# A change to a kernel

A Trainium2 kernel in raw Bass. Each change is traced through the code before it is run; then its result is given, and at the end why.

## The inputs

From the reference program:

~~~python
D_MODEL = 2048
BATCH = 1
SEQ = 256
DEPTH = 2
PLE_DIM = 256
POOL_EXPAND = 2
E_POOL = POOL_EXPAND * D_MODEL
POOL_WINDOWS = (2, 4, 8, 16)
N_POOL_GROUPS = len(POOL_WINDOWS)
G_POOL = E_POOL // N_POOL_GROUPS
N_HEADS = D_MODEL // 128
Q_RANK = 512
KV_RANK = 512
NOPE_DIM = 128
ROPE_DIM = 64
V_DIM = 128
QK_DIM = NOPE_DIM + ROPE_DIM
E_MLA = N_HEADS * V_DIM
ROPE_THETA = 10000.0
Q_BLOCK = 128
SM_SCALE = QK_DIM ** -0.5
NEG_INF = -1e30
EPS = 1e-6
N_POOL_LAYERS = (DEPTH + 1) // 2
N_MLA_LAYERS = DEPTH // 2
MLA_IN_DIM = Q_RANK + KV_RANK + ROPE_DIM + E_MLA
DEPTH_2 = 1
MEM_LEN = 256
HEAD_DIM = 64
A_WIDTH = 3 * D_MODEL // 8
A_HEADS = A_WIDTH // HEAD_DIM
A_PATTERNS = ((128, 1), (512, 4), (2048, 16))
B_WIDTH = D_MODEL // 4
B_HEADS = B_WIDTH // HEAD_DIM
BLOCK_Q = 128
C_HEADS = 4
C_VW = 3 * D_MODEL // 8
C_DV = C_VW // C_HEADS
C_DK = C_DV // 2
C_KW = C_HEADS * C_DK
C_GATE_RANK = 16
C_GATE_TAU = 16.0
C_CHUNK = 64
MIX_WIDTH = A_WIDTH + B_WIDTH + C_VW
def setup_inputs(seed=0):
    out = dict(first_inputs(seed))
    for name, value in second_inputs(seed + 1).items():
        if name != "x":
            out[name + "_2"] = value
    return out
def setup_inputs(seed=0):
    import zlib
    import numpy as np
    out = dict(_drawn_inputs(seed))
    spreads = {}
    factors = {'pool_scale': 2.949,
     'mla_q_norm': 4.87,
     'mla_kv_norm': 3.716,
     'ple_norm': 8.0,
     'mem_norm_2': 8.0,
     'f_bias_2': 64.0,
     'c_gate_b_2': 7.554,
     'c_norm_2': 5.779,
     'norm_cross_2': 8.0,
     'conv_b_2': 38.233,
     'norm_ffn_2': 8.0}
    for name, (base, spread) in spreads.items():
        noise = np.random.default_rng([zlib.crc32(name.encode()), seed]).standard_normal(out[name].shape)
        drawn = base * np.exp(spread * noise) if base else spread * noise
        out[name] = __import__('jax').numpy.asarray(drawn.astype(out[name].dtype))
    for name, factor in factors.items():
        out[name] = (out[name] * factor).astype(out[name].dtype)
    return out
~~~

## The kernel

This version passes the check below. Parts that the changes do not touch are left out, as marked.

~~~python
import math
from contextlib import ExitStack, contextmanager
import numpy as np
import concourse.bass as bass
from concourse import mybir
F32, F32R, I32 = mybir.dt.float32, mybir.dt.float32r, mybir.dt.int32
ACT = mybir.ActivationFunctionType
ALU = mybir.AluOpType
AXX = mybir.AxisListType.X
D = 2048
T = 256
KT = D // 128
NCH = D // 512
# ... lines 14 to 20 left out
A_H, B_H, C_H, C_DK, C_DV = 12, 8, 4, 96, 192
# ... lines 22 to 33 left out
MASKED = -1e30
RAW, RING, LEAD = 8, 4, 3
LINEARS = [("pool", 160, 24), ("pool_out", 64, 4), ("proj0", 4, 4), ("gate0", 32, 4), ("mla_in", 49, 7), ("uq", 12, 6),
# ... lines 37 to 39 left out
CHUNKS_END = {n: sum(c for _, _, c in LINEARS[:k + 1]) for k, (n, _, _) in enumerate(LINEARS)}
TOTAL_UNITS = UNITS_END["down"]
GAIN_TILES = [
    [("pre0", 16), ("pre1", 16), ("ple0", 16), ("ple1", 16), ("pool_scale", 32), ("q_norm", 4), ("kv_norm", 4), ("mix", 16)],
    [("cross", 16), ("ffn", 16), ("mem", 16), ("conv_b", 43)],
    [("conv_w0", 43), ("conv_w1", 43)],
    [("conv_w2", 43)],
]
GAIN = {name: 128 * t + sum(n for _, n in tile[:k]) for t, tile in enumerate(GAIN_TILES) for k, (name, _) in enumerate(tile)}
def shape_constants():
    s, t = np.arange(128)[:, None], np.arange(256)[None, :]
    ident = np.eye(128, dtype=np.float32)
# ... lines 52 to 59 left out
    causal = np.where(s + 128 - t >= 0, 0.0, MASKED).astype(np.float32)
# ... lines 61 to 90 left out
    def at(self, name, k=0):
        v = self.n.get(name, 0) + k
        return self.reg * self.per[name] + v if self.reg is not None and self.per.get(name) else v
    def add(self, name, k=1):
        self.n[name] = self.n.get(name, 0) + k
    @contextmanager
    def loop(self, reg, turns, **per):
        begin = dict(self.n)
        self.reg, self.per = reg, per
        yield
        got = {k: v - begin.get(k, 0) for k, v in self.n.items() if v != begin.get(k, 0)}
        assert got == {k: v for k, v in per.items() if v}, f"loop counts {got}, said {per}"
        for k, v in got.items():
            self.n[k] = begin.get(k, 0) + turns * v
        self.reg, self.per = None, {}
def units_of(nkt, width=512):
# ... lines 107 to 110 left out
def build(nc, a, out):
# ... lines 112 to 114 left out
    def S(name):
        if name not in sems:
            sems[name] = ctx.enter_context(nc.semaphore(name))
        return sems[name]
    base = (nc.sbuf_base + 63) // 64 * 64
    limit = nc.sbuf_usable_end
    def at(name, off, shape, dt=F32):
        size = int(np.prod(shape[1:])) * 4
        assert base + off + size <= limit, (name, base + off + size - limit)
        return nc.alloc_sbuf_tensor_at(name, shape, dt, offset=base + off)[:]
# ... lines 125 to 133 left out
    ident = fixed("identity", [128, 128])
    gain = fixed("gain_columns", [128, 512])
    causal = fixed("causal_mask", [128, 256])
    junk = fixed("junk", [128, 512])
    sums = fixed("square_sums", [128, 16, 2, 4])
    ms = fixed("mean_square", [128, 16, 2])
    rt = fixed("root", [128, 16, 2])
    rstd = fixed("rstd", [128, 16, 2])
# ... lines 142 to 144 left out
    def arena(name, off, shape, dt=F32):
        return at(name, A0 + off, shape, dt)
    xh = arena("x_hi", 0, [128, KT, T], F32R)
    xl = arena("x_lo", 16384, [128, KT, T], F32R)
    rows = arena("gain_rows", 32768, [128, 4, 128])
# ... lines 150 to 158 left out
    outt = arena("mixer_out", 65536, [128, 2, D])
# ... lines 160 to 168 stand in the diff
    gm = arena("mla_gate", 42496, [128, 2, D])
# ... lines 170 to 179 left out
    posi = arena("positions", 112640, [128, 2], I32)
    posf = arena("positions_f", 112672, [128, 2])
    freqs = arena("rope_freq", 112704, [128, 32])
# ... lines 183 to 190 left out
    LG_ = [arena(f"logits{j}", 7680 * j + 5632, [128, 512]) for j in range(4)]
# ... lines 192 to 195 left out
    KVM = 115456 - 512
    memt = arena("mem_tokens", 32768, [128, 2, D])
    kvm = arena("mem_kv", KVM, [128, 2, 1024])
    z = arena("z", 32768, [128, 2, Z_W])
    relb = arena("rel_bias", 82112, [128, A_H, T])
    mix = arena("mixed", 94400, [128, 2, D])
# ... lines 202 to 228 left out
    osq = arena("gla_squares", 32768 + 4 * Z_W, [128, 2, C_H, C_DV])
# ... lines 230 to 238 stand in the diff
    fout = arena("final_out", 8192, [128, 2, D])
    ps = ctx.enter_context(nc.psum_tensor("ps", [128, 8, 512], F32))[:]
    def MM(s, tt):
        return ps[:, 2 * s + tt, :]
    def TB(b):
        return ps[:, 4 + b, :]
# ... lines 245 to 257 left out
    def tokens(ap):
        return ap.rearrange("(t p) n -> p t n", p=128)
    UNITS_POOL = 4 * 8 + 2 * 4
    WB = len(WINDOWS)
    def products(eng, linear, more=0):
        eng.wait_ge(S("w_used"), UNITS_END[linear] + RING + more)
    def evacuated(eng, linear):
# ... lines 265 to 270 stand in the diff
    def gated(eng, n, chunks=4):
        eng.wait_ge(S("gated"), 2 + 4 * n + chunks)
# ... lines 273 to 278 stand in the diff
        t = Tally()
        def unit(src, kts, width):
            slot = t.n.get("unit", 0) % RAW
            sp.wait_ge(S("w_lo"), t.at("unit", 1))
            if t.reg is not None:
                sp.sem_inc(S("units_begun"), 1)
            n = len(kts) * width
            dst = raw[:, slot, 0:n].rearrange("p (k n) -> p k n", n=width)
            sp.dma_start(dst, src).then_inc(S(f"raw_full{slot}"), 16)
            t.add("unit")
        def chunk(w, nkt, col, width=512):
            for kts in units_of(nkt, width):
# ... lines 291 to 313 stand in the diff
                    chunk(w_pool, KT, g * 1024 + (half * E_POOL + c * 512))
# ... lines 315 to 318 left out
        with sp.Fori(0, 2) as g, t.loop(g, 2, unit=32):
            for c in range(2):
                chunk(w_pout, 32, g * 1024 + c * 512)
        def columns(w, col=0):
            with sp.Fori(0, 2) as g, t.loop(g, 2, unit=16):
                for c in range(2):
                    chunk(w, KT, g * 1024 + (c * 512 + col))
        def layer_end(n):
            for c in range(NCH):
                chunk(w_proj[n], 2, c * 512)
            columns(w_gate[n])
# ... lines 330 to 336 left out
        with sp.Fori(0, 2) as g, t.loop(g, 2, unit=8):
# ... lines 338 to 343 left out
        with sp.Fori(0, 6) as g, t.loop(g, 6, unit=16):
# ... lines 345 to 351 left out
        with sp.Fori(0, 10) as g, t.loop(g, 10, unit=16):
# ... lines 353 to 364 left out
    def _(pe):
        t = Tally()
        pe.sem_inc(S("w_used"), RING)
# ... lines 368 to 373 left out
        def to_bank(src, f0, tiles=2):
            b = take_bank()
            for k in range(tiles):
                for tt in range(2):
                    f = f0 + k * 128
                    last = pe.transpose(TB(b)[:, k * 256 + tt * 128:k * 256 + tt * 128 + 128], src[:, tt, f:f + 128], ident)
            last.then_inc(S("t_full"), 1)
        def xpose(src, nkt, ready=None):
            for g in range(nkt // 2):
                if ready:
                    ready(g)
                to_bank(src, g * 256)
        def last_banks(n):
            total = t.n["bank"]
            def ready(k):
                if k % 2 == 0:
                    g = total - n + k // 2
                    pe.wait_ge(S(f"t_free{g % 4}"), g // 4 + 2)
            return ready
        def chunk(xhi, xlo, nkt, width=512, ready=None):
# ... lines 394 to 396 left out
            for kts in units:
# ... lines 398 to 410 left out
                last.then_inc(S("w_used"), 1)
                t.add("unit")
# ... lines 413 to 424 stand in the diff
            last = pe.transpose(TB(b)[:, n * 128:n * 128 + r], rows[0:r, n, :], ident[0:r, 0:r])
        last.then_inc(S("t_full"), 1)
        pe.wait_ge(S("h_in"), 32)
        xpose(h, KT)
        pe.wait_ge(S("band_in"), 16)
        ready = last_banks(8)
        with pe.Fori(0, WB) as g, t.loop(g, WB, unit=UNITS_POOL, chunk=6, set0=3, set1=3, bank=8, bank0=2, bank1=2,
                                         bank2=2, bank3=2):
# ... lines 433 to 448 left out
            for b in range(4):
                pe.wait_ge(S(f"t_free{b}"), t.at(f"bank{b}", 1))
            before = []
# ... lines 452 to 454 left out
            for c in range(2):
# ... lines 456 to 476 stand in the diff
        for tt in range(2):
            last = pe.transpose(TB(b)[0:64, tt * 128:tt * 128 + 128], kpe[:, tt, :], ident)
        last.then_inc(S("t_full"), 1)
# ... lines 480 to 485 left out
        with pe.Fori(0, 2) as g, t.loop(g, 2, unit=8, chunk=4, set0=2, set1=2):
            for c in range(4):
                chunk(klh, kll, 4, ready=ready_kv if c == 0 else None)
        def attention(name, heads, d, dv, v_src, keys0=128, pe_part=False, forget=False):
# ... lines 490 to 531 left out
                t.add("at", 4)
# ... lines 533 to 549 stand in the diff
        b = take_bank()
        pe.matmul(TB(b)[0:A_H, 0:384], reltab, relone, start=True, stop=True).then_inc(S("t_full"), 1)
        b = take_bank()
        for tt in range(2):
            last = pe.transpose(TB(b)[0:16, tt * 128:tt * 128 + 128], z[:, tt, Z_GL:Z_GL + 16], ident)
        last.then_inc(S("t_full"), 1)
        banks_read(pe, t)
        for tt in range(2):
# ... lines 558 to 589 left out
        for tt in range(2):
# ... lines 591 to 608 left out
        for hd in range(C_H):
            v0, v1 = (z[:, tt, Z_VC + hd * C_DV:Z_VC + (hd + 1) * C_DV] for tt in range(2))
            pe.matmul(ps[:, hd, 0:C_DV], gat[:, 0, hd, :], v0, start=True, stop=True)
            pe.matmul(ps[:, hd, C_DV:2 * C_DV], gat[:, 2, hd, :], v0, start=True, stop=False)
# ... lines 613 to 644 stand in the diff
    @block.scalar
    def _(act):
        t = Tally()
        def hi(k):
            for _ in range(k):
                u = t.n.get("unit", 0)
                if t.reg is not None or u < TOTAL_UNITS:
                    slot = u % RAW
                    full = 16 * (u // RAW + 1)
                    act.wait_ge(S(f"raw_full{slot}"), t.reg * (t.per["unit"] * 16 // RAW) + full if t.reg is not None else full)
                    act.wait_ge(S("w_used"), t.at("unit", 1))
                    act.activation(w_hi[:, u % RING, :], raw[:, slot, :], ACT.Copy).then_inc(S("w_hi"), 1)
                t.add("unit")
        def chunk(units):
            hi(units)
            s = t.n.get("chunk", 0) % 2
            t.add("chunk")
            act.wait_ge(S("w_used"), t.at("unit", RING - LEAD))
            return s
        def skip(units):
            hi(units)
            t.add("chunk")
        def xpose_hi(dst, nkt, g0=None):
# ... lines 668 to 678 left out
        def square(src, dst, scale=1.0):
            if t.n.get("junk"):
                act.wait_ge(S("junk_written"), t.at("junk"))
            act.activation(junk, src, ACT.Square, scale=scale, accum_out=dst).then_inc(S("junk_written"), 1)
            t.add("junk")
        def squares(src, slot):
            for tt in range(2):
                for c in range(NCH):
# ... lines 687 to 692 stand in the diff
        def read_out(s, dst, func=ACT.Copy, scale=None, width=512):
# ... lines 694 to 700 stand in the diff
            last = act.activation(gain[:, n * 128:n * 128 + r], TB(0)[:, n * 128:n * 128 + r], ACT.Copy)
        last.then_inc(S("t_free0"), 1)
# ... lines 703 to 710 stand in the diff
        act.wait_ge(S("rstd0"), 1)
        with act.Fori(0, WB) as g, t.loop(g, WB, unit=UNITS_POOL, chunk=6, bank=8):
# ... lines 713 to 720 left out
            for c in range(2):
                for k2 in range(2):
                    b = t.n["bank"] % 4
                    act.wait_ge(S("t_full"), t.at("bank", 1))
                    for k in range(2):
                        f = c * 4 + 2 * k2 + k
                        last = act.activation(y32[:, bass.ds(g * 8 + f, 1), :].rearrange("p o n -> p (o n)"),
                                              TB(b)[:, k * 256:k * 256 + 256], ACT.Copy,
                                              scale=gain[:, bass.ds(g * 8 + (GAIN["pool_scale"] + f), 1)])
                    last.then_inc(S(f"t_free{b}"), 1)
                    t.add("bank")
        banks_read(act, t)
# ... lines 733 to 768 stand in the diff
        read_out(chunk(1), lambda tt: kpe[:, tt, :], scale=3, width=64)
        with act.Fori(0, 2) as g, t.loop(g, 2, unit=16, chunk=2):
# ... lines 771 to 784 left out
        with act.Fori(0, 2) as g, t.loop(g, 2, unit=8, chunk=4):
            for c in range(4):
                read_out(chunk(2), lambda tt: kv[:, tt, bass.ds(g * 2048 + c * 512, 512)], scale=5)
        def attention(heads, d, keys0=128, pe_part=False):
            nk = keys0 + 256
            with act.Fori(0, heads // 4) as i, t.loop(i, heads // 4, at=4):
# ... lines 791 to 801 left out
                for j in range(4):
                    act.wait_ge(S("at_PT"), t.at("at", 1 + j))
                    act.activation(PTS[j].rearrange("p k n -> p (k n)")[:, 0:nk], TB(j)[:, 0:nk], ACT.Copy).then_inc(S("at_PTE"), 1)
# ... lines 805 to 826 stand in the diff
        act.activation(relrow, TB(b)[0:A_H, 0:384], ACT.Copy).then_inc(S(f"t_free{b}"), 1)
        t.add("bank")
        act.wait_ge(S("ones_set"), 2)
        act.wait_ge(S("t_full"), t.at("bank", 1))
        b = t.n["bank"] % 4
        act.activation(glt[0:16, :], TB(b)[0:16, 0:256], ACT.Copy).then_inc(S(f"t_free{b}"), 1)
# ... lines 833 to 841 left out
        act.activation(la, la, ACT.Exp, scale=-1.0).then_inc(S("gate_exp"), 1)
# ... lines 843 to 876 left out
        for tt in range(2):
# ... lines 878 to 880 left out
# ... lines 881 to 919 stand in the diff
            skip(len(units_of(FKT)))
# ... lines 921 to 924 left out
    def _(dve):
# ... lines 926 to 929 left out
        dve.sem_inc(S("gated"), 2)
        dve.sem_inc(S("at_done"), 4)
        dve.sem_inc(S("at_PTE"), 4)
        def link(ins):
            ins.then_inc(S("dve_chain"), 1)
            t.add("chain")
            dve.wait_ge(S("dve_chain"), t.at("chain"))
        def lo(k):
            for _ in range(k):
                u = t.n.get("unit", 0)
                if t.reg is not None or u < TOTAL_UNITS:
                    dve.wait_ge(S("w_hi"), t.at("unit", 1))
                    dve.tensor_tensor(w_lo[:, u % RING, :], raw[:, u % RAW, :], w_hi[:, u % RING, :].bitcast(F32), ALU.subtract)\
                       .then_inc(S("w_lo"), 1)
                t.add("unit")
        def chunk(units):
            lo(units)
            s = t.n.get("chunk", 0) % 2
            t.add("chunk")
            dve.wait_ge(S("w_used"), t.at("unit", RING - LEAD))
            return s
        def skip(units):
            lo(units)
            t.add("chunk")
        def xpose_lo(dst, hi_part, nkt, g0=None):
            for g in range(nkt // 2):
# ... lines 956 to 961 left out
                else:
                    for k in range(2):
                        c = g0 + 2 * g + k
                        last = dve.scalar_tensor_tensor(dst[:, 2 * g + k, :], TB(b)[:, k * 256:k * 256 + 256], gain[:, c:c + 1],
                                                        hi_part[:, 2 * g + k, :].bitcast(F32), ALU.mult, ALU.subtract)
# ... lines 967 to 972 stand in the diff
        def inverse(slot):
            dve.wait_ge(S(f"root{slot}"), 1)
            dve.reciprocal(rstd[:, slot, :], rt[:, slot, :]).then_inc(S(f"rstd{slot}"), 1)
            dve.wait_ge(S(f"rstd{slot}"), 1)
        def norm(slot, width=D):
            dve.wait_ge(S(f"sums{slot}"), 1)
            mean(slot, width)
            inverse(slot)
        dve.wait_ge(S("pos_in"), 32)
        link(dve.tensor_copy(posf, posi))
        for tt in range(2):
            last = dve.tensor_scalar(ang[:, tt, :], freqs, posf[:, tt:tt + 1], None, ALU.mult)
# ... lines 985 to 992 left out
        link(dve.tensor_scalar(red, red, -2 * math.pi, math.pi / 2, ALU.mult, ALU.add))
        link(dve.tensor_tensor(red, red, ang, ALU.add))
        dve.tensor_scalar(red, red, PI, -PI, ALU.min, ALU.max).then_inc(S("rope_reduced"), 1)
        dve.tensor_scalar(ang, ang, PI, -PI, ALU.min, ALU.max).then_inc(S("rope_reduced"), 1)
# ... lines 997 to 1004 stand in the diff
            xpose_lo(pll, plh, 8)
# ... lines 1006 to 1019 left out
        def columns(turns=2, units=8):
            with dve.Fori(0, turns) as g, t.loop(g, turns, unit=2 * units, chunk=2):
                for c in range(2):
                    skip(units)
        def layer_end(n, slot, mixer):
            evacuated(dve, mixer)
# ... lines 1026 to 1032 stand in the diff
                                                    ALU.mult, ALU.mult)
                link(last)
# ... lines 1035 to 1063 stand in the diff
        evacuated(dve, "mla_in")
# ... lines 1065 to 1076 left out
        last = rope(kpe[:, :, 0:32], kpe[:, :, 32:64], rc_cos, rc_sin, [x[:, :, 0, :] for x in (ra, rb, rc_, rd)])
# ... lines 1078 to 1083 left out
        with dve.Fori(0, 2) as g, t.loop(g, 2, unit=8, chunk=4):
# ... lines 1085 to 1088 left out
        for tt in range(2):
# ... lines 1090 to 1095 left out
        def attention(heads, dv, scale, mask, put, keys0=128):
# ... lines 1097 to 1118 left out
        def gated_into(q, hd, src, r):
            g = gm[:, q, bass.ds(hd * VD, VD)]
# ... lines 1121 to 1138 stand in the diff
        dve.wait_ge(S("hyb_in"), 16 * 7)
        t.add("bank", 2)
        for tt in range(2):
            dve.tensor_tensor(lx[:, tt, C_KW:C_KW + B_H], z[:, tt, Z_FL:Z_FL + B_H], fbias, ALU.add)
        for tt in range(2):
            dve.wait_ge(S("t_full"), t.at("bank", 1))
# ... lines 1145 to 1162 left out
        def attn_part(tt, lv, first=False):
# ... lines 1164 to 1174 left out
        for tt in range(2):
# ... lines 1176 to 1185 left out
        for tt in range(2):
# ... lines 1187 to 1195 left out
        link(dve.tensor_tensor(oc8, oc8, cnb.unsqueeze(1).broadcast_to([128, 8, C_DV]), ALU.mult))
# ... lines 1197 to 1227 stand in the diff
            dve.wait_ge(S("t_full"), t.at("bank", 2))
# ... lines 1229 to 1267 stand in the diff
        dve.wait_ge(S("final_gain_in"), 16)
        for tt in range(2):
# ... lines 1270 to 1272 left out
    def _(pool):
# ... lines 1274 to 1283 left out
                t.add("at", 4)
# ... lines 1285 to 1295 stand in the diff
        products(pool, "z")
# ... lines 1297 to 1343 left out
~~~

## The check

Each version is built for the chip and then run in the instruction-level simulator with its race detector on. The run must end, and the outputs must be finite and agree with the reference within bounds. A version can fail by a data race, a semaphore race, a deadlock, NaN or inf, wrong values, a read of memory that it has not written, or a refusal by the build. The simulator fills memory that was never written with NaN and refuses most reads of bytes that still belong to an earlier tile. The race detector takes semaphore waits and drains, with what follows from them, as order. Queue order serves between TensorE's matmuls and transposes, except in the row-tile case below; on another engine it does not order a compute instruction's write after an earlier compute instruction's read, whatever the distance. It also counts as data races, when nothing orders them, two engines on one PSUM bank and 32-partition quadrant, reads included; two matmuls from different row tiles of one tiling mode into one bank and quadrant; and two Pool instructions in which different Q7 cores both read or both write the same 16 partitions, the cores being counted from each operand's start partition. A wait on an engine's compute instruction covers its earlier compute instructions. Most reads of SBUF or PSUM bytes last written under another tensor's name are refused, padding included.

## Change 1, to the kernel above

~~~diff
--- before.py
+++ after.py
@@ -160,9 +160,9 @@
     proj = arena("ple_proj", 81920, [128, 2, D])
     pgain = arena("post_gain", 98304, [128, D])
     sig = arena("ple_gate", 106496, [128, 2, 2, 512])
-    ptok = arena("ple_tokens", 114688, [128, 2, 256])
-    ph = arena("ple_hi", 116736, [128, 2, T], F32R)
-    pl = arena("ple_lo", 118784, [128, 2, T], F32R)
+    ptok = arena("ple_tokens", 116736, [128, 2, 256])
+    ph = arena("ple_hi", 118784, [128, 2, T], F32R)
+    pl = arena("ple_lo", 120832, [128, 2, T], F32R)
     lat = arena("latents", 32768, [128, 2, 1024])
     kpe = arena("k_pe", 40960, [128, 2, 64])
     kpt = arena("k_pe_T", 41472, [64, T])
@@ -230,9 +230,9 @@
     cqt = arena("cross_q", 32768, [128, 2, 512])
     cot = arena("cross_out", 36864, [128, 2, 512])
     fy = arena("ffn_y", 32768, [128, FKT, T])
-    fgs = arena("ffn_gate", 76800, [128, 2, 512])
-    fvs = arena("ffn_val", 80896, [128, 2, 512])
-    fcv = arena("ffn_conv", 84992, [128, 4, T])
+    fgs = arena("ffn_gate", 108544, [128, 2, 512])
+    fvs = arena("ffn_val", 112640, [128, 2, 512])
+    fcv = arena("ffn_conv", 116736, [128, 4, T])
     fyl = arena("ffn_y_lo", 32768, [128, FKT, T], F32R)
     fyh = arena("ffn_y_hi", 76800, [128, FKT, T], F32R)
     fgain = arena("final_gain", 0, [128, D])
@@ -265,6 +265,9 @@
         for back in (2, 1):
             c = CHUNKS_END[linear] - back
             eng.wait_ge(S(f"mm_free{c % 2}"), c // 2 + 2)
+    def chunk_out(eng, linear, c):
+        n = CHUNKS_END[linear] - 4 + c
+        eng.wait_ge(S(f"mm_free{n % 2}"), n // 2 + 2)
     def banks_read(eng, t):
         for b in range(4):
             eng.wait_ge(S(f"t_free{b}"), (t.n["bank"] - b + 3) // 4 + 1)
@@ -273,6 +276,17 @@
     AT = {"mla": 0, "a": 16, "b": 28, "cross": 36, "end": 40}
     def heads_done(eng, before):
         eng.wait_ge(S("at_done"), AT[before] + 4)
+    vectors = {"pre0": a["pre_norm"][0], "pre1": a["pre_norm"][1], "ple0": a["ple_norm"][0], "ple1": a["ple_norm"][1],
+               "pool_scale": a["pool_scale"][0], "q_norm": a["mla_q_norm"][0], "kv_norm": a["mla_kv_norm"][0],
+               "mix": a["norm_mix_2"][0], "cross": a["norm_cross_2"][0], "ffn": a["norm_ffn_2"][0],
+               "mem": a["mem_norm_2"], "conv_b": a["conv_b_2"][0], "conv_w0": a["conv_w_2"][0, 0],
+               "conv_w1": a["conv_w_2"][0, 1], "conv_w2": a["conv_w_2"][0, 2]}
+    def load_gains(eng, tiles, sem):
+        for n in tiles:
+            at_row = 0
+            for name, r in GAIN_TILES[n]:
+                eng.dma_start(rows[at_row:at_row + r, n, :], vectors[name].rearrange("(r c) -> r c", c=128)).then_inc(S(sem), 16)
+                at_row += r
     block = ctx.enter_context(nc.Block())
     @block.sync
     def _(sp):
@@ -291,23 +305,9 @@
                 unit(w[:, kts[0]:kts[-1] + 1, bass.ds(col, width)], kts, width)
         def load(dst, src, sem):
             sp.dma_start(dst, src).then_inc(S(sem), 16)
-        load(ident, a["c_ident"], "ident_in")
         for tt in range(2):
             load(h[:, tt, :], a["x"][0, tt * 128:(tt + 1) * 128, :], "h_in")
-        vectors = {"pre0": a["pre_norm"][0], "pre1": a["pre_norm"][1], "ple0": a["ple_norm"][0], "ple1": a["ple_norm"][1],
-                   "pool_scale": a["pool_scale"][0], "q_norm": a["mla_q_norm"][0], "kv_norm": a["mla_kv_norm"][0],
-                   "mix": a["norm_mix_2"][0], "cross": a["norm_cross_2"][0], "ffn": a["norm_ffn_2"][0],
-                   "mem": a["mem_norm_2"], "conv_b": a["conv_b_2"][0], "conv_w0": a["conv_w_2"][0, 0],
-                   "conv_w1": a["conv_w_2"][0, 1], "conv_w2": a["conv_w_2"][0, 2]}
-        for n, tile in enumerate(GAIN_TILES):
-            at_row = 0
-            for name, r in tile:
-                load(rows[at_row:at_row + r, n, :], vectors[name].rearrange("(r c) -> r c", c=128), "rows_in")
-                at_row += r
-        load(posi, a["positions"].rearrange("o (t p) -> p (o t)", p=128), "pos_in")
-        load(freqs, a["c_freq"].broadcast_to([128, 32]), "pos_in")
         load(band.rearrange("p w n -> p (w n)"), a["c_band"], "band_in")
-        load(causal, a["c_causal"], "causal_in")
         with sp.Fori(0, WB) as g, t.loop(g, WB, unit=UNITS_POOL):
             for half in range(2):
                 for c in range(2):
@@ -413,12 +413,32 @@
             t.add("chunk")
             t.add(f"set{s}")
             return s
+        def first_chunk(src, source_ready=None):
+            first = t.n["bank"]
+            def turn(g):
+                if source_ready:
+                    source_ready(g)
+                to_bank(src, g * 256)
+            def ready(k):
+                if k % 2 == 0:
+                    if k // 2 + 3 < KT // 2:
+                        turn(k // 2 + 3)
+                    n = first + k // 2
+                    pe.wait_ge(S(f"t_free{n % 4}"), n // 4 + 2)
+            for g in range(3):
+                turn(g)
+            chunk(xh, xl, KT, ready=ready)
+        def linear(src, source_ready=None):
+            first_chunk(src, source_ready)
+            for _ in range(3):
+                chunk(xh, xl, KT)
         def columns(xhi=xh, xlo=xl, nkt=KT, turns=2, ready=None):
             with pe.Fori(0, turns) as g, t.loop(g, turns, unit=2 * len(units_of(nkt)), chunk=2, set0=1, set1=1):
                 for c in range(2):
                     chunk(xhi, xlo, nkt, ready=ready if c == 0 else None)
         pe.wait_ge(S("ident_in"), 16)
-        pe.wait_ge(S("rows_in"), 16 * sum(len(x) for x in GAIN_TILES))
+        pe.wait_ge(S("rows_in0"), 16 * len(GAIN_TILES[0]))
+        pe.wait_ge(S("rows_in1"), 16 * sum(len(x) for x in GAIN_TILES[1:]))
         b = take_bank()
         for n, tile in enumerate(GAIN_TILES):
             r = sum(x for _, x in tile)
@@ -456,21 +476,18 @@
                 pe.wait_ge(S(before[c][0]), before[c][1])
                 for k2 in range(2):
                     to_bank(mxs[:, c, :, :], k2 * 256)
+        pe.wait_ge(S("ple_in0"), 16)
+        xpose(ptok, 2)
+        ready_ple = last_banks(1)
         columns(yh, yl, 32, ready=lambda k: pe.wait_ge(S("y_lo"), k // 8 + 1) if k % 8 == 0 else None)
-        def layer_end(n):
-            pe.wait_ge(S(f"ple_in{n}"), 16)
-            xpose(ptok, 2)
-            ready = last_banks(1)
+        def layer_end(n, ready_ple):
             for c in range(NCH):
-                chunk(ph, pl, 2, ready=ready if c == 0 else None)
-            xpose(h, KT, lambda g: pe.wait_ge(S(f"h_post{n}"), g // 2 + 1))
-            columns(ready=last_banks(8))
-        layer_end(0)
-        gated(pe, 0)
-        xpose(h, KT)
-        ready = last_banks(8)
-        for n, width in enumerate((512, 512, 64)):
-            chunk(xh, xl, KT, width, ready if n == 0 else None)
+                chunk(ph, pl, 2, ready=ready_ple if c == 0 else None)
+            linear(h, lambda g: pe.wait_ge(S(f"h_post{n}"), g // 2 + 1))
+        layer_end(0, ready_ple)
+        first_chunk(h, lambda g: gated(pe, 0, g // 2 + 1))
+        chunk(xh, xl, KT)
+        chunk(xh, xl, KT, 64)
         columns()
         pe.wait_ge(S("k_roped"), 1)
         b = take_bank()
@@ -533,17 +550,17 @@
             pe.wait_ge(S("at_done"), t.at("at", 4))
         pe.wait_ge(S("mla_ready"), 1)
         attention("mla", HEADS, 128, VD, lambda kb, hd: kv[:, kb, bass.ds(hd * 256 + 128, 128)], pe_part=True)
-        xpose(gm, KT)
-        columns(ready=last_banks(8))
-        layer_end(1)
+        pe.wait_ge(S("ple_in1"), 16)
+        xpose(ptok, 2)
+        ready_ple = last_banks(1)
+        linear(gm)
+        layer_end(1, ready_ple)
         pe.wait_ge(S("mem_in"), 16)
-        xpose(memt, KT)
-        ready = last_banks(8)
-        for c in range(2):
-            chunk(xh, xl, KT, ready=ready if c == 0 else None)
-        gated(pe, 1)
-        xpose(h, KT)
-        columns(turns=6, ready=last_banks(8))
+        first_chunk(memt)
+        chunk(xh, xl, KT)
+        first_chunk(h, lambda g: gated(pe, 1, g // 2 + 1))
+        chunk(xh, xl, KT)
+        columns(turns=5)
         chunk(xh, xl, KT, 24)
         evacuated(pe, "z")
         pe.wait_ge(S("hyb_in"), 16 * 7)
@@ -613,32 +630,35 @@
             last = pe.matmul(ps[:, hd, C_DV:2 * C_DV], gat[:, 1, hd, :], v1, start=False, stop=True)
         last.then_inc(S("gla_o"), 1)
         pe.wait_ge(S("mix_ready"), 1)
-        xpose(mix, KT)
-        columns(ready=last_banks(8))
-        evacuated(pe, "out2")
-        xpose(h, KT)
-        chunk(xh, xl, KT, ready=last_banks(8))
+        linear(mix)
+        first_chunk(h, lambda g: chunk_out(pe, "out2", g // 2))
         evacuated(pe, "cq")
         attention("cross", 4, 128, 128, lambda kb, hd: kvm[:, kb, bass.ds(hd * 128 + 512, 128)], keys0=256)
         xpose(cot, 4)
         ready = last_banks(2)
         for c in range(NCH):
             chunk(xh, xl, 4, ready=ready if c == 0 else None)
-        evacuated(pe, "co")
-        xpose(h, KT)
-        def up_pair(width, ready=None):
-            before = []
-            for r in (ready, None):
-                s = chunk(xh, xl, KT, width, r)
-                before.append((f"mm_free{s}", t.at(f"set{s}", 1)))
-            for n, src in enumerate((fgs, fvs)):
-                pe.wait_ge(S(before[n][0]), before[n][1])
-                for k2 in range(2):
-                    to_bank(src, k2 * 256, min(2, width // 128 - 2 * k2))
-        ready = last_banks(8)
-        with pe.Fori(0, 10) as g, t.loop(g, 10, unit=16, chunk=2, set0=1, set1=1, bank=4, bank0=1, bank1=1, bank2=1, bank3=1):
-            up_pair(512, ready)
-        up_pair(384)
+        first_chunk(h, lambda g: chunk_out(pe, "co", g // 2))
+        def to_features(src, width, s, v):
+            pe.wait_ge(S(f"mm_free{s}"), v)
+            for k2 in range(2):
+                to_bank(src, k2 * 256, min(2, width // 128 - 2 * k2))
+        def gate_out(width):
+            s = t.n["chunk"] % 2
+            to_features(fgs, width, s, t.at(f"set{s}", 1))
+        def up_turn(width, next_width):
+            chunk(xh, xl, KT, width)
+            gate_out(width)
+            chunk(xh, xl, KT, next_width)
+            s = t.n["chunk"] % 2
+            to_features(fvs, width, s, t.at(f"set{s}", 1))
+        with pe.Fori(0, 9) as g, t.loop(g, 9, unit=16, chunk=2, set0=1, set1=1, bank=4, bank0=1, bank1=1, bank2=1, bank3=1):
+            up_turn(512, 512)
+        up_turn(512, 384)
+        chunk(xh, xl, KT, 384)
+        gate_out(384)
+        s = (t.n["chunk"] - 1) % 2
+        to_features(fvs, 384, s, t.at(f"set{s}", 1))
         for c in range(NCH):
             chunk(fyh, fyl, FKT, ready=lambda k: pe.wait_ge(S("fy_lo"), k // 8 + 1) if k % 8 == 0 and c == 0 else None)
         assert t.n["unit"] == TOTAL_UNITS and t.n["chunk"] == CHUNKS_END["down"], t.n
@@ -687,6 +707,23 @@
                     square(src[:, tt, c * 512:(c + 1) * 512], sums[:, slot, tt, c:c + 1])
             act.wait_ge(S("junk_written"), t.at("junk"))
             act.sem_inc(S(f"sums{slot}"), 1)
+        def first_chunk(g0=None, src=None, slot=None):
+            for g in range(KT // 2):
+                xpose_hi(xh[:, 2 * g:2 * g + 2, :], 2, None if g0 is None else g0 + 2 * g)
+                hi(1)
+                if src is not None:
+                    c, tt = g // 2, g % 2
+                    square(src[:, tt, c * 512:(c + 1) * 512], sums[:, slot, tt, c:c + 1])
+            if src is not None:
+                act.wait_ge(S("junk_written"), t.at("junk"))
+                act.sem_inc(S(f"sums{slot}"), 1)
+                root(slot)
+            s = t.n["chunk"] % 2
+            t.add("chunk")
+            act.wait_ge(S("w_used"), t.at("unit", RING - LEAD))
+            if src is not None:
+                act.wait_ge(S(f"rstd{slot}"), 1)
+            return s
         def root(slot):
             act.wait_ge(S(f"mean_square{slot}"), 1)
             act.activation(rt[:, slot, :], ms[:, slot, :], ACT.Sqrt).then_inc(S(f"root{slot}"), 1)
@@ -694,7 +731,12 @@
             for tt in range(2):
                 last = act.activation(dst(tt), MM(s, tt)[:, 0:width], func, scale=1.0 if scale is None else rstd[:, scale, tt:tt + 1])
             last.then_inc(S(f"mm_free{s}"), 1)
+        act.dma_start(ident, a["c_ident"]).then_inc(S("ident_in"), 16)
+        load_gains(act, (0,), "rows_in0")
         hi(LEAD)
+        act.wait_ge(S("h_in"), 32)
+        squares(h, 0)
+        root(0)
         act.wait_ge(S("t_full"), 1)
         for n, tile in enumerate(GAIN_TILES):
             r = sum(x for _, x in tile)
@@ -703,8 +745,6 @@
         t.add("bank")
         act.wait_ge(S("t_free0"), 2)
         xpose_hi(xh, KT, GAIN["pre0"])
-        squares(h, 0)
-        root(0)
         act.wait_ge(S("rope_reduced"), 2)
         act.activation(rc_sin, ang, ACT.Sin)
         act.activation(rc_cos, red, ACT.Sin).then_inc(S("rope_tables"), 1)
@@ -733,36 +773,24 @@
         products(act, "pool")
         for n in range(4):
             act.activation(yh[:, 8 * n:8 * n + 8, :], y32[:, 8 * n:8 * n + 8, :], ACT.Copy).then_inc(S("y_hi"), 1)
-        def mixer_out(units, slot):
-            with act.Fori(0, 2) as g, t.loop(g, 2, unit=2 * units, chunk=2, junk=4):
-                for c in range(2):
-                    s = chunk(units)
-                    for tt in range(2):
-                        square(MM(s, tt), sums[:, slot, tt, bass.ds(g * 2 + c, 1)])
-                    read_out(s, lambda tt: outt[:, tt, bass.ds(g * 1024 + c * 512, 512)])
+        def mixer_chunk(s, slot, c):
+            for tt in range(2):
+                square(MM(s, tt), sums[:, slot, tt, c:c + 1])
+            read_out(s, lambda tt: outt[:, tt, c * 512:(c + 1) * 512])
         def layer_end(n, slot):
             root(slot)
-            xpose_hi(ph, 2)
             for c in range(NCH):
                 read_out(chunk(1), lambda tt: proj[:, tt, c * 512:(c + 1) * 512])
-            xpose_hi(xh, KT, GAIN[f"ple{n}"])
-            squares(h, slot + 1)
-            root(slot + 1)
-            act.wait_ge(S(f"rstd{slot + 1}"), 1)
-            with act.Fori(0, 2) as g, t.loop(g, 2, unit=16, chunk=2, gated=2):
-                for c in range(2):
-                    s = chunk(8)
-                    act.wait_ge(S("gated"), t.at("gated", 1))
-                    t.add("gated")
-                    read_out(s, lambda tt: sig[:, c, tt, :], ACT.Sigmoid, scale=slot + 1)
-        mixer_out(16, 1)
+            for c in range(NCH):
+                s = first_chunk(GAIN[f"ple{n}"], h, slot + 1) if c == 0 else chunk(8)
+                act.wait_ge(S("gated"), 4 * n + c + 1)
+                read_out(s, lambda tt: sig[:, c % 2, tt, :], ACT.Sigmoid, scale=slot + 1)
+        xpose_hi(ph, 2)
+        for c in range(NCH):
+            mixer_chunk(chunk(16), 1, c)
         layer_end(0, 1)
-        xpose_hi(xh, KT, GAIN["pre1"])
-        squares(h, 3)
-        root(3)
-        act.wait_ge(S("rstd3"), 1)
         for c in range(2):
-            s = chunk(8)
+            s = first_chunk(GAIN["pre1"], h, 3) if c == 0 else chunk(8)
             for tt in range(2):
                 square(MM(s, tt), sums[:, 4 + c, tt, 0:1], rstd[:, 3, tt:tt + 1])
             read_out(s, lambda tt: lat[:, tt, c * 512:(c + 1) * 512], scale=3)
@@ -805,22 +833,17 @@
                 t.add("at", 4)
         attention(HEADS, 128, pe_part=True)
         heads_done(act, "a")
-        xpose_hi(xh, KT)
-        mixer_out(8, 6)
+        xpose_hi(ph, 2)
+        for c in range(NCH):
+            mixer_chunk(chunk(8) if c else first_chunk(), 6, c)
         layer_end(1, 6)
-        xpose_hi(xh, KT, GAIN["mem"])
-        squares(memt, 8)
-        root(8)
-        act.wait_ge(S("rstd8"), 1)
         for c in range(2):
-            read_out(chunk(8), lambda tt: kvm[:, tt, c * 512:(c + 1) * 512], scale=8)
-        xpose_hi(xh, KT, GAIN["mix"])
-        squares(h, 9)
-        root(9)
-        act.wait_ge(S("rstd9"), 1)
-        with act.Fori(0, 6) as g, t.loop(g, 6, unit=16, chunk=2):
+            read_out(chunk(8) if c else first_chunk(GAIN["mem"], memt, 8), lambda tt: kvm[:, tt, c * 512:(c + 1) * 512], scale=8)
+        for c in range(2):
+            read_out(chunk(8) if c else first_chunk(GAIN["mix"], h, 9), lambda tt: z[:, tt, c * 512:(c + 1) * 512], scale=9)
+        with act.Fori(0, 5) as g, t.loop(g, 5, unit=16, chunk=2):
             for c in range(2):
-                read_out(chunk(8), lambda tt: z[:, tt, bass.ds(g * 1024 + c * 512, 512)], scale=9)
+                read_out(chunk(8), lambda tt: z[:, tt, bass.ds(g * 1024 + (c * 512 + 1024), 512)], scale=9)
         read_out(chunk(1), lambda tt: z[:, tt, 6144:Z_W], scale=9, width=24)
         act.wait_ge(S("t_full"), t.at("bank", 1))
         b = t.n["bank"] % 4
@@ -881,39 +904,39 @@
         act.activation(cst[:, 1, :], cst[:, 0, :], ACT.Sqrt).then_inc(S("gla_root"), 1)
         t.add("bank", 2 + 1 + 2 * 7)
         act.wait_ge(S("gla_o"), 1)
-        xpose_hi(xh, KT)
-        for c in range(NCH):
+        first_chunk()
+        for c in range(1, NCH):
             skip(8)
         products(act, "out2")
-        xpose_hi(xh, KT, GAIN["cross"])
-        evacuated(act, "out2")
-        squares(h, 10)
-        root(10)
-        act.wait_ge(S("rstd10"), 1)
-        read_out(chunk(8), lambda tt: cqt[:, tt, :], scale=10)
+        read_out(first_chunk(GAIN["cross"], h, 10), lambda tt: cqt[:, tt, :], scale=10)
         attention(4, 128, keys0=256)
         heads_done(act, "end")
         xpose_hi(xh, 4)
         for c in range(NCH):
             skip(2)
         products(act, "co")
-        xpose_hi(xh, KT, GAIN["ffn"])
-        evacuated(act, "co")
-        squares(h, 11)
-        root(11)
-        act.wait_ge(S("rstd11"), 1)
-        def up_pair(width):
-            read_out(chunk(8), lambda tt: fgs[:, tt, 0:width], scale=11, width=width)
-            skip(8)
+        read_out(first_chunk(GAIN["ffn"], h, 11), lambda tt: fgs[:, tt, :], scale=11)
+        def silu_conv(width):
             act.wait_ge(S("conv_done"), t.at("conv", 1))
             act.activation(fcv[:, 0:width // 128, :], fcv[:, 0:width // 128, :], ACT.Silu).then_inc(S("conv_silu"), 1)
             t.add("conv")
             t.add("bank", 4)
-        with act.Fori(0, 10) as g, t.loop(g, 10, unit=16, chunk=2, conv=1, bank=4):
-            up_pair(512)
-        up_pair(384)
-        banks_read(act, t)
-        for n in range(6):
+        def up_turn(width, next_width):
+            skip(8)
+            hi(4)
+            silu_conv(width)
+            read_out(chunk(4), lambda tt: fgs[:, tt, 0:next_width], scale=11, width=next_width)
+        with act.Fori(0, 9) as g, t.loop(g, 9, unit=16, chunk=2, conv=1, bank=4):
+            up_turn(512, 512)
+        up_turn(512, 384)
+        for n in range(4):
+            act.wait_ge(S("y_pairs"), 2 * n + 2)
+            act.activation(fyh[:, 8 * n:8 * n + 8, :], fy[:, 8 * n:8 * n + 8, :], ACT.Copy).then_inc(S("fy_hi"), 1)
+            hi(2)
+        t.add("chunk")
+        silu_conv(384)
+        act.wait_ge(S("y_pairs"), 11)
+        for n in range(4, 6):
             k = slice(8 * n, min(8 * n + 8, FKT))
             act.activation(fyh[:, k, :], fy[:, k, :], ACT.Copy).then_inc(S("fy_hi"), 1)
         for c in range(NCH):
@@ -967,6 +990,18 @@
                 last.then_inc(S(f"t_free{b}"), 1)
                 t.add("bank")
                 t.add("xh")
+        def first_chunk(g0=None, slot=None, between=None):
+            for g in range(KT // 2):
+                k = slice(2 * g, 2 * g + 2)
+                xpose_lo(xl[:, k, :], xh[:, k, :], 2, None if g0 is None else g0 + 2 * g)
+                lo(1)
+                if between:
+                    between(g)
+            if slot is not None:
+                norm(slot)
+            s = t.n["chunk"] % 2
+            t.add("chunk")
+            return s
         def mean(slot, width, cols=NCH):
             link(dve.reduce_sum(ms[:, slot, :], sums[:, slot, :, 0:cols], AXX))
             dve.tensor_scalar(ms[:, slot, :], ms[:, slot, :], 1.0 / width, EPS, ALU.mult, ALU.add).then_inc(S(f"mean_square{slot}"), 1)
@@ -997,8 +1032,8 @@
         lo(LEAD)
         t.add("bank")
         dve.wait_ge(S("t_free0"), 2)
+        norm(0)
         xpose_lo(xl, xh, KT, GAIN["pre0"])
-        norm(0)
         with dve.Fori(0, WB) as g, t.loop(g, WB, unit=UNITS_POOL, chunk=6, bank=8, xh=4):
             for c in range(3):
                 skip(8)
@@ -1026,7 +1061,7 @@
             mean(slot, D)
             inverse(slot)
             dve.wait_ge(S(f"post_gain_in{n}"), 16)
-            for c in range(NCH):
+            def update(c):
                 cols = slice(c * 512, c * 512 + 512)
                 for tt in range(2):
                     last = dve.scalar_tensor_tensor(outt[:, tt, cols], outt[:, tt, cols], rstd[:, slot, tt:tt + 1], pgain[:, cols],
@@ -1035,29 +1070,31 @@
                 for tt in range(2):
                     last = dve.tensor_tensor(h[:, tt, cols], h[:, tt, cols], outt[:, tt, cols], ALU.add)
                 last.then_inc(S(f"h_post{n}"), 1)
-            xpose_lo(pl, ph, 2)
+            update(0)
+            skip(1)
+            update(1)
+            for c in range(3):
+                skip(1)
+            first_chunk(GAIN[f"ple{n}"], slot + 1, lambda g: update(g + 2) if g < 2 else None)
+            evacuated(dve, f"proj{n}")
             for c in range(NCH):
-                skip(1)
-            xpose_lo(xl, xh, KT, GAIN[f"ple{n}"])
-            norm(slot + 1)
-            evacuated(dve, f"proj{n}")
-            with dve.Fori(0, 2) as g, t.loop(g, 2, unit=16, chunk=2, chain=2):
-                for c in range(2):
-                    s = chunk(8)
-                    k = t.n["chunk"] - 1
-                    dve.wait_ge(S(f"mm_free{s}"), g * 1 + (k // 2 + 2))
-                    for tt in range(2):
-                        last = dve.tensor_tensor(sig[:, c, tt, :], sig[:, c, tt, :], proj[:, tt, bass.ds(g * 1024 + c * 512, 512)], ALU.mult)
-                    link(last)
-                    for tt in range(2):
-                        hc = h[:, tt, bass.ds(g * 1024 + c * 512, 512)]
-                        last = dve.tensor_tensor(hc, hc, sig[:, c, tt, :], ALU.add)
-                    last.then_inc(S("gated"), 1)
+                if c:
+                    lo(8)
+                    t.add("chunk")
+                dve.wait_ge(S("w_used"), t.at("unit", RING - LEAD))
+                k = t.n["chunk"] - 1
+                dve.wait_ge(S(f"mm_free{k % 2}"), k // 2 + 2)
+                cols = slice(c * 512, c * 512 + 512)
+                for tt in range(2):
+                    last = dve.tensor_tensor(sig[:, c % 2, tt, :], sig[:, c % 2, tt, :], proj[:, tt, cols], ALU.mult)
+                link(last)
+                for tt in range(2):
+                    last = dve.tensor_tensor(h[:, tt, cols], h[:, tt, cols], sig[:, c % 2, tt, :], ALU.add)
+                last.then_inc(S("gated"), 1)
+        xpose_lo(pl, ph, 2)
         columns(units=16)
         layer_end(0, 1, "pool_out")
-        xpose_lo(xl, xh, KT, GAIN["pre1"])
-        norm(3)
-        skip(8)
+        first_chunk(GAIN["pre1"], 3)
         skip(8)
         skip(1)
         columns()
@@ -1121,18 +1158,16 @@
             return dve.scalar_tensor_tensor(g, src, r, g, ALU.mult, ALU.mult)
         dve.wait_ge(S("causal_in"), 16)
         attention(HEADS, VD, (NOPE + ROPE) ** -0.5, lambda hd: causal, gated_into)
-        t.add("bank", 8)
-        t.n["bank"] -= 8
-        xpose_lo(xl, xh, KT)
-        columns()
+        xpose_lo(pl, ph, 2)
+        first_chunk()
+        for c in range(1, NCH):
+            skip(8)
         layer_end(1, 6, "mla_out")
-        xpose_lo(xl, xh, KT, GAIN["mem"])
-        norm(8)
+        first_chunk(GAIN["mem"], 8)
         skip(8)
+        first_chunk(GAIN["mix"], 9)
         skip(8)
-        xpose_lo(xl, xh, KT, GAIN["mix"])
-        norm(9)
-        columns(6)
+        columns(5)
         skip(1)
         evacuated(dve, "z")
         products(dve, "z")
@@ -1197,31 +1232,29 @@
         dve.wait_ge(S("rc_silu"), 1)
         mc = mix[:, :, A_W + B_W:D]
         dve.tensor_tensor(mc, mc, oc.rearrange("p t h n -> p t (h n)"), ALU.mult).then_inc(S("mix_ready"), 1)
-        xpose_lo(xl, xh, KT)
         def add_chunk(s, col):
             for tt in range(2):
                 hc = h[:, tt, bass.ds(col, 512)]
                 last = dve.tensor_tensor(hc, hc, MM(s, tt), ALU.add)
             last.then_inc(S(f"mm_free{s}"), 1)
-        with dve.Fori(0, 2) as g, t.loop(g, 2, unit=16, chunk=2):
-            for c in range(2):
-                add_chunk(chunk(8), g * 1024 + c * 512)
-        xpose_lo(xl, xh, KT, GAIN["cross"])
-        norm(10)
-        skip(8)
+        s = first_chunk()
+        dve.wait_ge(S("w_used"), t.at("unit", RING - LEAD))
+        add_chunk(s, 0)
+        for c in range(1, NCH):
+            add_chunk(chunk(8), c * 512)
+        first_chunk(GAIN["cross"], 10)
         attention(4, 128, 128 ** -0.5, None, into(cot, 128, 0), keys0=256)
         xpose_lo(xl, xh, 4)
         for c in range(NCH):
             add_chunk(chunk(2), c * 512)
-        xpose_lo(xl, xh, KT, GAIN["ffn"])
-        norm(11)
-        def up_pair(width, tile):
+        first_chunk(GAIN["ffn"], 11)
+        def up_turn(width, tile, then, units=8):
             nt = width // 128
-            skip(8)
-            s = chunk(8)
+            s = chunk(units)
             for tt in range(2):
                 last = dve.tensor_scalar(fvs[:, tt, 0:width], MM(s, tt)[:, 0:width], rstd[:, 11, tt:tt + 1], None, ALU.mult)
             last.then_inc(S(f"mm_free{s}"), 1)
+            lo(min(then, 1))
             b0 = t.n["bank"] % 4
             bank = lambda k: TB((b0 + k // 2) % 4)[:, (k % 2) * 256:(k % 2) * 256 + 256]
             col = lambda name, k: gain[:, bass.ds(tile + (GAIN[name] + k), 1)]
@@ -1229,39 +1262,47 @@
             for k in range(nt):
                 last = dve.tensor_scalar(fcv[:, k, :], bank(k), col("conv_w2", k), col("conv_b", k), ALU.mult, ALU.add)
             link(last)
+            lo(min(then, 1))
             for k in range(nt):
                 last = dve.scalar_tensor_tensor(fcv[:, k, 1:T], bank(k)[:, 0:T - 1], col("conv_w1", k), fcv[:, k, 1:T], ALU.mult, ALU.add)
             link(last)
+            lo(min(then, 1))
             for k in range(nt):
                 last = dve.scalar_tensor_tensor(fcv[:, k, 2:T], bank(k)[:, 0:T - 2], col("conv_w0", k), fcv[:, k, 2:T], ALU.mult, ALU.add)
                 if k == 1:
                     last.then_inc(S(f"t_free{b0}"), 1)
-                elif k == nt - 1:
-                    last.then_inc(S(f"t_free{(b0 + 1) % 4}"), 1)
+            link(last)
+            dve.sem_inc(S(f"t_free{(b0 + 1) % 4}"), 1)
+            dve.sem_inc(S("conv_done"), 1)
             t.add("bank", 2)
-            dve.wait_ge(S(f"t_free{(b0 + 1) % 4}"), t.at("conv") + (b0_count(b0 + 1)))
-            dve.nop().then_inc(S("conv_done"), 1)
             t.add("conv")
+            if then:
+                skip(then - 3)
+            dve.wait_ge(S("t_full"), t.at("bank", 2))
             dve.wait_ge(S("conv_silu"), t.at("conv"))
-            dve.wait_ge(S("t_full"), t.at("bank", 2))
             for k2 in range(2):
                 n = min(2, nt - 2 * k2)
                 b = t.n["bank"] % 4
-                dve.tensor_tensor(fy[:, bass.ds(tile + 2 * k2, n), :], fcv[:, 2 * k2:2 * k2 + n, :],
-                                  TB(b)[:, 0:n * 256].rearrange("p (k n) -> p k n", n=256), ALU.mult).then_inc(S(f"t_free{b}"), 1)
+                ins = dve.tensor_tensor(fy[:, bass.ds(tile + 2 * k2, n), :], fcv[:, 2 * k2:2 * k2 + n, :],
+                                        TB(b)[:, 0:n * 256].rearrange("p (k n) -> p k n", n=256), ALU.mult)
+                ins.then_inc(S("y_pairs") if k2 else S(f"t_free{b}"), 1)
                 t.add("bank")
-        b_start = t.n["bank"]
-        def b0_count(b):
-            b %= 4
-            n = (b_start - b + 3) // 4
-            return n + 2
-        with dve.Fori(0, 10) as g, t.loop(g, 10, unit=16, chunk=2, chain=2, bank=4, conv=1):
-            up_pair(512, g * 4)
-        up_pair(384, 40)
-        for n in range(6):
+            dve.wait_ge(S("y_pairs"), t.at("pair", 1))
+            dve.sem_inc(S(f"t_free{b}"), 1)
+            t.add("pair")
+        with dve.Fori(0, 9) as g, t.loop(g, 9, unit=16, chunk=2, chain=3, bank=4, conv=1, pair=1):
+            up_turn(512, g * 4, 8)
+        up_turn(512, 36, 8)
+        def y_lo(n):
             k = slice(8 * n, min(8 * n + 8, FKT))
             dve.wait_ge(S("fy_hi"), n + 1)
             dve.tensor_tensor(fyl[:, k, :], fy[:, k, :], fyh[:, k, :].bitcast(F32), ALU.subtract).then_inc(S("fy_lo"), 1)
+        for n in range(4):
+            y_lo(n)
+            lo(2)
+        up_turn(384, 40, 0, units=0)
+        for n in range(4, 6):
+            y_lo(n)
         for c in range(NCH):
             add_chunk(chunk(len(units_of(FKT))), c * 512)
         norm(12)
@@ -1285,11 +1326,16 @@
         def load(dst, src, sem):
             pool.dma_start(dst, src).then_inc(S(sem), 16)
         def layer_end(n):
-            products(pool, "pool" if n == 0 else "ukv", 1)
+            products(pool, "pool" if n == 0 else "ukv", 8)
             load(pgain, a["post_norm"][n:n + 1, :].broadcast_to([128, D]), f"post_gain_in{n}")
-            load(ptok, tokens(a["p"][n, 0]), f"ple_in{n}")
+        load(posi, a["positions"].rearrange("o (t p) -> p (o t)", p=128), "pos_in")
+        load(freqs, a["c_freq"].broadcast_to([128, 32]), "pos_in")
+        load_gains(pool, (1, 2, 3), "rows_in1")
+        load(causal, a["c_causal"], "causal_in")
+        load(ptok, tokens(a["p"][0, 0]), "ple_in0")
         layer_end(0)
         pool.wait_ge(S("mla_ready"), 2)
+        load(ptok, tokens(a["p"][1, 0]), "ple_in1")
         stage(HEADS, 128, lambda hd: qt[:, :, bass.ds(hd * 192, 192)], lambda hd: kv[:, :, bass.ds(hd * 256, 128)], q_cols=192)
         layer_end(1)
         load(memt, tokens(a["mem_2"][0]), "mem_in")
~~~

### Trace

1. Hunks in diff order.
- Arena moves: `ple_tokens` to 116736, `ple_hi` to 118784, `ple_lo` to 120832. `fgs` to 108544, `fvs` to 112640, `fcv` to 116736.
- New `chunk_out`; `vectors` and `load_gains` are shared; sp loses the ident, gain, position and causal loads.
- PE: new `first_chunk`/`linear`, split `rows_in0`/`rows_in1`, ptok transposes moved ahead of the mixer linear.
- PE: `linear`/`first_chunk` replace `xpose` plus `columns`; the up part becomes `up_turn`.
- ACT: `first_chunk`, own loads of ident and gain tile 0, squares of h earlier, unrolled linears, `silu_conv`, and `fyh` groups 0 to 3 written before the last conv.
- DVE: `first_chunk`, `update(c)` spread out, `up_turn` with new `y_pairs` counting, `y_lo` for n=0..3 moved ahead of the last turn.
- Pool: early loads, and `ptok` of layer 1 after `mla_ready` 2.

2. Space. `pl` ends at 120832 + 2048 = 122880. `kvm` starts at 115456 - 512 = 114944 and takes 8192, ending at 123136, and it already fits. No growth.

3. Does the layer 1 `ptok` load hit live data? `gm` ends at 42496 + 16384 = 58880. The tensors for kv and qt stand in lines left out, so the overlap cannot be settled. Nothing printed places a live tensor there.

4. Are the start loads complete before use? ident raises `ident_in` to 16 and PE waits 16. Tile 0 has eight vectors, so 128 on `rows_in0`; tiles 1 to 3 have 4 + 2 + 1 = 7, so 112 on `rows_in1`. PE waits for exactly these totals, each the full sum of its semaphore, so an early partial count cannot satisfy them.

5. Can `first_chunk` deadlock? PE issues turns 0, 1, 2, then at k=0 turn 3, then waits for bank 0. At k=2 it issues turn 4, which needs bank `first`, already seen free. ACT at g frees its share and then runs `hi(1)`. With three lead units that hi works on unit U+3+g and waits for `w_used` U+4+g; less the preset of 4, that needs U+g units used, so PE unit g-1 of this chunk. That unit needs bank g-1, not bank g. No cycle. The last trip, g=7, needs unit 6, likewise behind bank 6.

6. Post-norm interleave: PE turn g needs `h_post` g//2+1. Turns 0 to 3 need 1 or 2, given by `update(0)` and `update(1)`. Turns 4 and 5 need 3, given by `update(2)` after DVE g=0; turns 6 and 7 need 4, given after g=1. ACT squares h chunk g//2 only after `t_full` of turn g, which follows the same `h_post`. The order holds.

7. Is `sig` overwritten early? ACT waits `gated` 4n+c+1. With the preset 2, n=0 c=2 needs 3, so the c=0 update is done; n=1 c=0 needs 5, so layer 0's c=2 is done. Closed by `act.wait_ge(S("gated"), 4 * n + c + 1)`.

8. `chunk_out(pe, "out2", g // 2)` waits for the `mm_free` of output chunk c, which DVE raises when adding it into h. The first source read follows that add. ACT's squares read h after `t_full`. Fine.

9. Up turns. Gate chunk 0 comes from `first_chunk`. PE turn g: value chunk g, transposes of `fgs` g, gate chunk g+1, transposes of `fvs` g. ACT overwrites `fgs` with gate g+1 after `conv_done` g, which DVE raises after reading the banks those `fgs` transposes filled. That is ordered. `fcv` is reused by DVE only after its own product, and `y_pairs` is waited for. `y_pairs` rises once per turn, to 11 after the last.

10. The tail: do the `fyh` writes hit the moved buffers? FKT is 43 (`conv_b` has 43 rows, and the tiles reach 40 + 3). `fyh` starts at 76800 with 256 * 4 = 1024 bytes per k tile and ends at 120832. Thus `fgs` (108544 to 112640), `fvs` (112640 to 116736) and `fcv` (116736 to 120832) lie inside it. Groups by n, eight tiles each:
- n=0: 76800 to 84992.
- n=1: 84992 to 93184.
- n=2: 93184 to 101376.
- n=3: tiles 24 to 31, 101376 to 109568.

The n=3 group ends 1024 bytes past the start of `fgs`: 76800 + 31 * 1024 = 108544. Tile 31 of `fyh` is exactly `fgs[:, 0, 0:256]`.

11. Is `fgs` still live then? ACT's `up_turn(512, 384)` ends with `read_out(chunk(4), ... fgs[:, tt, 0:384])`, the gate of turn 10. Next ACT runs the loop writing `fyh[:, 8 * n:8 * n + 8, :]` with `y_pairs` waits 2, 4, 6, 8. PE reads turn 10's `fgs` in `gate_out(384)`, after `chunk(xh, xl, KT, 384)`. Its k2=0 bank reads columns 0 to 255 of tt=0, the overlapped bytes.

12. Does any wait put PE's read before the n=3 write? `y_pairs` 8 speaks of turns 0 to 7 only. Let value chunk 10 be units U to U+7. ACT has converted through U+2. The three `hi(2)` calls before n=3 convert U+3 to U+8. The last waits for `w_used` U+9, less preset 4, so U+5 units used: PE has finished unit U+4. `gate_out` comes after U+7. The write therefore has no wait covering the read; `silu_conv(384)`, which does wait for the conv, stands after the loop.

13. Does an opposite order exist? PE's waits before `gate_out` are for weight units through U+7, the `mm_free` of value 9 and of gate 10, and free banks. ACT converts U+7 and U+8 before the n=3 write, so none of these follows that write. `fy_lo` is waited for only in the down linear. The two accesses are unordered both ways, on different engines, in SBUF. If the write lands first, PE transposes values stored under `ffn_y_hi`.

14. Remaining tail: n=4 and n=5 write 109568 to 120832 after `y_pairs` 11, when `fgs`, `fvs` and `fcv` have all been consumed. The product for `y_pairs` 11 reads `fcv` and the `fvs` transposes, so these are ordered. DVE's `y_lo(3)` writes `fyl` in place over `fy` tiles 24 to 31, after `fy_hi` 4; no clash.

15. Weighing: the checks of the semaphores, banks and interleaved norms closed; the left-out layout around the early ptok load remains unseen. The overlap of 1024 bytes between `fyh` tile 31 and the live `fgs` of turn 10 is in printed numbers, and no wait orders it on any schedule. The forecast is a data race between ACT's n=3 write and PE's transpose read.

Verdict before the run: it fails with a data race (chance of passing: 4 in 100).

### Result

The version deadlocked.

~~~text
DeadlockException: Deadlock detected!
simulate(): machine quiescent with 45 timeline(s) still parked — deadlock:
  core 0 I-10601: parked on SemWait { wait: SyncWait { sync_type: semaphore, id: 158, ant_name: Some("mean_square0"), wait_mode: sem_ge_imm, wait_value: Some(1), wait_reg: None }, receive_overhead_ns: 8 }
  core 0 I-13615: parked on SemWait { wait: SyncWait { sync_type: semaphore, id: 118, ant_name: Some("t_free0"), wait_mode: sem_ge_imm, wait_value: Some(2), wait_reg: None }, receive_overhead_ns: 11 }
  core 0 I-16274: parked on SemWait { wait: SyncWait { sync_type: semaphore, id: 114, ant_name: Some("w_used"), wait_mode: sem_ge_imm, wait_value: Some(172), wait_reg: None }, receive_overhead_ns: 8 }
  core 0 I-2396: parked on SemWait { wait: SyncWait { sync_type: semaphore, id: 118, ant_name: Some("t_free0"), wait_mode: sem_ge_imm, wait_value: Some(2), wait_reg: None }, receive_overhead_ns: 29 }
[cut]
~~~

## Trying a fix

The message, cut after four waits, shows a cycle between ACT and DVE. The change placed `squares(h, 0)` and `root(0)` before ACT's gain copies, so ACT waits there for `mean_square0` 1. DVE raises that in `norm(0)`, which stands behind `dve.wait_ge(S("t_free0"), 2)`. Count 2 comes from ACT's last gain copy, behind `root(0)`. One parked `t_free0` wait is thus DVE's; the other is likely PE's. Count 172 is Pool's `products(pool, "pool", 8)`, 160 + 4 + 8, merely downstream. The mean needs only ACT's squares, so `norm(0)` belongs before the `t_free0` wait; this keeps the early squares. Behind it stands the race of steps 10 to 12: `ffn_y_hi` tiles 24 to 31 end at 109568, inside `fgs`. The three buffers must start there, 1024 bytes higher.

~~~diff
--- before.py
+++ after.py
@@ -231,7 +231,7 @@
     cot = arena("cross_out", 36864, [128, 2, 512])
     fy = arena("ffn_y", 32768, [128, FKT, T])
-    fgs = arena("ffn_gate", 108544, [128, 2, 512])
-    fvs = arena("ffn_val", 112640, [128, 2, 512])
-    fcv = arena("ffn_conv", 116736, [128, 4, T])
+    fgs = arena("ffn_gate", 109568, [128, 2, 512])
+    fvs = arena("ffn_val", 113664, [128, 2, 512])
+    fcv = arena("ffn_conv", 117760, [128, 4, T])
     fyl = arena("ffn_y_lo", 32768, [128, FKT, T], F32R)
     fyh = arena("ffn_y_hi", 76800, [128, FKT, T], F32R)
@@ -1032,6 +1032,6 @@
         lo(LEAD)
         t.add("bank")
+        norm(0)
         dve.wait_ge(S("t_free0"), 2)
-        norm(0)
         xpose_lo(xl, xh, KT, GAIN["pre0"])
         with dve.Fori(0, WB) as g, t.loop(g, WB, unit=UNITS_POOL, chunk=6, bank=8, xh=4):
~~~

`norm(0)` then needs only `sums0` and `root0`, both raised by ACT before its gain copies, and `lo(LEAD)` needs only the three units that ACT converts first. The moved buffers end at 121856, below the 123136 that `kvm` already reaches, and groups 0 to 3 of `fyh` stop exactly where `fgs` starts; groups 4 and 5 wait for `y_pairs` 11. The main remaining risk is the early layer 1 `ptok` load against left-out tensors, or a hidden count. Chance of passing: 77 in 100.

The patched version passed the check.

The run confirms that the two hunks together pass, though not on a chip; neither was tested alone, so the race stays a reading of the code. Moving `norm(0)` and the buffers cures both faults and gives up no printed part of the change. "The three buffers must start there" is false: `fgs` alone starts at 109568, and writing group 3 after the last `gate_out` would also do. "Likely PE's" guesses at left-out lines.

## Why change 1 failed

The deciding rule follows from the code: each engine meets its waits in program order, so a signal that stands behind a wait cannot help to satisfy it. The Trainium skill's page on debugging hangs lists unsatisfiable semaphore waits as a cause of hangs, so a chip would hang too (not run). Before the change ScalarE called `root(0)` only after the gain copies and `xpose_hi`, which protected VectorE's later `norm(0)`.

The trace in hindsight. No step traced the opening waits between ScalarE and VectorE. Step 1 noted "squares of h earlier", but step 4 checked only load totals and step 5 only the weight units and banks inside `first_chunk`. Step 15 then said "the checks of the semaphores, banks and interleaved norms closed", though `mean_square0` against `t_free0` had never been traced. The diff printed both sides.

The verdict of a data race also fails: the program stops long before the tail, so that run did not reach the overlap.

The byte and unit counts of steps 10 to 13 hold on recount: the last ScalarE unit wait before group 3 proves only PE unit U+4 done, while `gate_out` follows U+7. The race is well supported but was never shown by a run. The patched version does not have it, because group 3 and `fgs` no longer share bytes.

To carry over. When a blocking helper such as `root(0)` moves earlier on one engine, find the partner instruction that answers it and list every wait ahead of that partner; none may depend on something the first engine issues after the moved call.
